# Prologue schedule across TensorE, ScalarE and VectorE: order of the x transposes, the hT hi/lo evacuation and the first weight units

A Trainium2 kernel in raw Bass, reviewed for correctness before it was run.

## The reference

~~~python
import jax, jax.numpy as jnp
from jax import lax
import numpy as np
D_MODEL = 2048
BATCH = 1
SEQ = 512
DEPTH = 1
D_MIX = D_MODEL
ATTN_WIDTH = D_MIX // 2
LRU_WIDTH = D_MIX - ATTN_WIDTH
ATTN_HEAD_DIM = 128
ATTN_HEADS = ATTN_WIDTH // ATTN_HEAD_DIM
LRU_BLOCKS = 8
LRU_BLOCK_W = LRU_WIDTH // LRU_BLOCKS
CONV_W = 4
LRU_C = 8.0
Q_BLOCK = 128
NORM_EPS = 1e-6
N_IN = 3 * ATTN_WIDTH + ATTN_HEADS + ATTN_WIDTH + LRU_WIDTH + LRU_WIDTH
SPLITS = (ATTN_WIDTH, 2 * ATTN_WIDTH, 3 * ATTN_WIDTH, 3 * ATTN_WIDTH + ATTN_HEADS,
          4 * ATTN_WIDTH + ATTN_HEADS, 4 * ATTN_WIDTH + ATTN_HEADS + LRU_WIDTH)
kernel_name = "hymba_fox_rglru_parallel_heads"
def _rmsnorm(x, g):
    x32 = x.astype(jnp.float32)
    y = x32 * lax.rsqrt(jnp.mean(x32 * x32, axis=-1, keepdims=True) + NORM_EPS)
    return (y * g.astype(jnp.float32)).astype(x.dtype)
def _forgetting_attention(q, k, v, log_f):
    B, S, H, Dh = q.shape
    qh = q.transpose(0, 2, 1, 3)
    kh = k.transpose(0, 2, 1, 3)
    vh = v.transpose(0, 2, 1, 3)
    c = jnp.cumsum(log_f, axis=1).transpose(0, 2, 1)
    kpos = jnp.arange(S)
    scale = ATTN_HEAD_DIM ** -0.5
    n_blocks = S // Q_BLOCK
    def block(i):
        start = i * Q_BLOCK
        qb = lax.dynamic_slice_in_dim(qh, start, Q_BLOCK, axis=2)
        cq = lax.dynamic_slice_in_dim(c, start, Q_BLOCK, axis=2)
        s = jnp.einsum('bhqd,bhkd->bhqk', qb, kh,
                       preferred_element_type=jnp.float32) * scale
        s = s + cq[..., :, None] - c[..., None, :]
        qpos = start + jnp.arange(Q_BLOCK)
        s = jnp.where(kpos[None, :] <= qpos[:, None], s, -jnp.inf)
        p = jax.nn.softmax(s, axis=-1)
        return jnp.einsum('bhqk,bhkd->bhqd', p.astype(vh.dtype), vh)
    out = lax.map(block, jnp.arange(n_blocks))
    return out.transpose(1, 0, 3, 2, 4).reshape(B, S, H * Dh)
def _causal_depthwise_conv(x, w, b):
    y = lax.conv_general_dilated(
        x, w[:, None, :].astype(x.dtype), window_strides=(1,),
        padding=[(CONV_W - 1, 0)], dimension_numbers=('NWC', 'WIO', 'NWC'),
        feature_group_count=x.shape[-1])
    return y + b.astype(x.dtype)
def _rg_lru(x, w_r, b_r, w_i, b_i, lam):
    B, S, C = x.shape
    xb = x.reshape(B, S, LRU_BLOCKS, LRU_BLOCK_W)
    r = jax.nn.sigmoid((jnp.einsum('bsnc,ncd->bsnd', xb, w_r).reshape(B, S, C) + b_r).astype(jnp.float32))
    i = jax.nn.sigmoid((jnp.einsum('bsnc,ncd->bsnd', xb, w_i).reshape(B, S, C) + b_i).astype(jnp.float32))
    log_a = -LRU_C * r * jax.nn.softplus(-lam.astype(jnp.float32))
    a = jnp.exp(log_a)
    mult = jnp.sqrt(-jnp.expm1(2.0 * log_a))
    u = mult * i * x.astype(jnp.float32)
    def combine(left, right):
        a1, b1 = left
        a2, b2 = right
        return a1 * a2, a2 * b1 + b2
    _, h = lax.associative_scan(combine, (a, u), axis=1)
    return h.astype(x.dtype)
def setup_inputs(seed: int = 0) -> dict:
    key = jax.random.key(seed)
    ks = jax.random.split(key, 16)
    f32 = jnp.float32
    x = jax.random.normal(ks[0], (BATCH, SEQ, D_MODEL), f32)
    norm_g = 1.0 + 0.01 * jax.random.normal(ks[1], (DEPTH, D_MODEL), f32)
    w_in = jax.random.normal(ks[2], (DEPTH, D_MODEL, N_IN), f32) * D_MODEL ** -0.5
    b_f = 2.0 + 0.5 * jax.random.normal(ks[3], (DEPTH, ATTN_HEADS), f32)
    conv_w = jax.random.normal(ks[4], (DEPTH, CONV_W, LRU_WIDTH), f32) * CONV_W ** -0.5
    conv_b = 0.01 * jax.random.normal(ks[5], (DEPTH, LRU_WIDTH), f32)
    w_rg = jax.random.normal(ks[6], (DEPTH, LRU_BLOCKS, LRU_BLOCK_W, LRU_BLOCK_W), f32) * LRU_BLOCK_W ** -0.5
    b_rg = 0.01 * jax.random.normal(ks[7], (DEPTH, LRU_WIDTH), f32)
    w_ig = jax.random.normal(ks[8], (DEPTH, LRU_BLOCKS, LRU_BLOCK_W, LRU_BLOCK_W), f32) * LRU_BLOCK_W ** -0.5
    b_ig = 0.01 * jax.random.normal(ks[9], (DEPTH, LRU_WIDTH), f32)
    a0 = jax.random.uniform(ks[10], (DEPTH, LRU_WIDTH), f32, minval=0.9, maxval=0.999)
    lru_lambda = jnp.log(a0) - jnp.log1p(-a0)
    attn_norm_g = 1.0 + 0.01 * jax.random.normal(ks[11], (DEPTH, ATTN_WIDTH), f32)
    lru_norm_g = 1.0 + 0.01 * jax.random.normal(ks[12], (DEPTH, LRU_WIDTH), f32)
    w_out = jax.random.normal(ks[13], (DEPTH, D_MIX, D_MODEL), f32) * D_MIX ** -0.5
    final_norm_g = 1.0 + 0.01 * jax.random.normal(ks[14], (D_MODEL,), f32)
    return {"x": x, "norm_g": norm_g, "w_in": w_in, "b_f": b_f, "conv_w": conv_w,
            "conv_b": conv_b, "w_rg": w_rg, "b_rg": b_rg, "w_ig": w_ig, "b_ig": b_ig,
            "lru_lambda": lru_lambda, "attn_norm_g": attn_norm_g, "lru_norm_g": lru_norm_g,
            "w_out": w_out, "final_norm_g": final_norm_g}
def reference(x, norm_g, w_in, b_f, conv_w, conv_b, w_rg, b_rg, w_ig, b_ig,
              lru_lambda, attn_norm_g, lru_norm_g, w_out, final_norm_g):
    B, S, _ = x.shape
    for l in range(DEPTH):
        h = _rmsnorm(x, norm_g[l])
        proj = jnp.einsum('bsd,dn->bsn', h, w_in[l])
        q, k, v, f_logit, z_attn, x_lru, z_lru = jnp.split(proj, SPLITS, axis=-1)
        log_f = jax.nn.log_sigmoid((f_logit + b_f[l]).astype(jnp.float32))
        attn = _forgetting_attention(q.reshape(B, S, ATTN_HEADS, ATTN_HEAD_DIM),
                                     k.reshape(B, S, ATTN_HEADS, ATTN_HEAD_DIM),
                                     v.reshape(B, S, ATTN_HEADS, ATTN_HEAD_DIM), log_f)
        attn = _rmsnorm(attn, attn_norm_g[l]) * jax.nn.silu(z_attn)
        u = _causal_depthwise_conv(x_lru, conv_w[l], conv_b[l])
        lru = _rg_lru(u, w_rg[l], b_rg[l], w_ig[l], b_ig[l], lru_lambda[l])
        lru = _rmsnorm(lru, lru_norm_g[l]) * jax.nn.silu(z_lru)
        mixed = jnp.concatenate([attn, lru], axis=-1)
        x = x + jnp.einsum('bsm,md->bsd', mixed, w_out[l])
    return _rmsnorm(x, final_norm_g)
_drawn_inputs = setup_inputs
def setup_inputs(seed=0):
    import zlib
    import numpy as np
    out = dict(_drawn_inputs(seed))
    spreads = {}
    factors = {'norm_g': 6.482,
     'conv_b': 16.832,
     'b_rg': 60.085,
     'b_ig': 54.901,
     'attn_norm_g': 64.0,
     'lru_norm_g': 64.0,
     'final_norm_g': 31.045}
    for name, (base, spread) in spreads.items():
        noise = np.random.default_rng([zlib.crc32(name.encode()), seed]).standard_normal(out[name].shape)
        drawn = base * np.exp(spread * noise) if base else spread * noise
        out[name] = __import__('jax').numpy.asarray(drawn.astype(out[name].dtype))
    for name, factor in factors.items():
        out[name] = (out[name] * factor).astype(out[name].dtype)
    return out
~~~

## The kernel before

This version passed the check below.

Parts that the change does not touch are left out, as marked.

~~~python
import concourse.bass as bass
from concourse import mybir
from contextlib import ExitStack
F32 = mybir.dt.float32
F32R = mybir.dt.float32r
ALU = mybir.AluOpType
ACT = mybir.ActivationFunctionType
AX_X = mybir.AxisListType.X
ds = bass.ds
P = 128
S = 512
TT = S // P
D = 2048
KC = D // P
W = D // 2
NH = W // P
EPS = 1e-6
SCALE = float(P) ** -0.5
LRU_C = 8.0
MASKED = -3.0e38
COL_Q, COL_K, COL_V = 0, W, 2 * W
COL_ZA = 3 * W + NH
COL_X = 4 * W + NH
COL_ZL = 5 * W + NH
RING = 4
CREDIT = RING
UCOLS = 1024
AHEAD = 3
VF = W + NH
A_GROUPS = 3
A_COLS = VF // A_GROUPS
A_FIRST = COL_V + (A_GROUPS - 1) * A_COLS
A_UNITS = 8
ROUNDS = 4
SLABS = 5
B_COLS = 2 * P
B_UNITS = 4
SLOTS = SLABS * B_UNITS
QUARTERS = 4
C_COLS = D // QUARTERS
C_UNITS = 8
N_A = A_GROUPS * A_UNITS
N_B = ROUNDS * SLOTS
N_C = QUARTERS * C_UNITS
B0 = N_A
C0 = N_A + N_B
TRI = [0, 128, 384, 768]
TRI_COLS = 1280
PT_AT = [0, 512, 1024, 896]
ATANH = [1.0 / 15, 1.0 / 13, 1.0 / 11, 1.0 / 9, 1.0 / 7, 1.0 / 5, 1.0 / 3]
V_CONVB, V_BR, V_BI, V_LAM, V_GA, V_GL, V_CONVW = range(7)
N_VEC = 10
def hybrid_layer(nc, x, norm_g, w_in, b_f, conv_w, conv_b, w_rg, b_rg, w_ig, b_ig, lru_lambda,
# ... lines 54 to 58 left out
    with ExitStack() as ctx:
# ... lines 60 to 72 left out
        def sem(name):
            return ctx.enter_context(nc.semaphore(name))
# ... lines 75 to 113 left out
        neg_c_dram = nc.dram_tensor("neg_c_dram", (NH, S), F32, kind="Internal").ap()
# ... lines 115 to 132 left out
        SPC = TT * NH + NH
# ... lines 134 to 148 left out
        bank = ctx.enter_context(nc.psum_tensor("bank", [P, 8, S], F32))
# ... lines 150 to 250 left out
        KIND_A, KIND_B, KIND_C = (2, A_COLS), (KC // B_UNITS, B_COLS), (2, C_COLS)
# ... lines 252 to 261 left out
                    "(k p) n -> p k n", p=P)).then_inc(raw_loaded[s], 16)
            for t in range(1, TT):
                for u in range(2 * t - 2, min(2 * t, RING)):
                    fetch(u, KIND_A, w_in2, 2 * P * u, A_FIRST)
                sp.dma_start(x_in[:, t, :], x_tiles[t]).then_inc(x_loaded[t], 16)
            for row, src in enumerate((conv_b, b_rg, b_ig, lru_lambda, attn_norm_g, lru_norm_g)):
                sp.dma_start(param_row[row * NH:(row + 1) * NH, :], src[0].rearrange("(n p) -> n p", p=P)
                             ).then_inc(params_loaded, 16)
            sp.dma_start(param_row[V_CONVW * NH:N_VEC * NH, :],
                         conv_w[0].rearrange("k (n p) -> (k n) p", p=P)).then_inc(params_loaded, 16)
            sp.dma_start(bf_all[:], b_f[0].partition_broadcast(P)).then_inc(params_loaded, 16)
            def load(n, s, kind, weights, row, col):
                wait_alone(sp, lo_ready, n + 1)
                fetch(s, kind, weights, row, col)
            for u in range(RING, A_UNITS):
                load(u, u % RING, KIND_A, w_in2, 2 * P * u, A_FIRST)
            with sp.Fori(1, A_GROUPS) as g:
                for u in range(A_UNITS):
                    load(g * A_UNITS + u, u % RING, KIND_A, w_in2, 2 * P * u,
                         A_FIRST - g * A_COLS)
            with sp.Fori(0, ROUNDS) as g:
                for s, col in enumerate((COL_K, COL_Q, COL_X, COL_ZL, COL_ZA)):
                    for u in range(B_UNITS):
                        load(g * SLOTS + (B0 + s * B_UNITS + u), u % RING, KIND_B,
                             w_in2, 4 * P * u, g * B_COLS + col)
                    if s == 1:
                        wait_alone(sp, gates_done, g * 2 + 1)
                        sp.dma_start(gate_w[:, 0:2, :], w_rg[0][ds(g * 2, 2)].rearrange("b c d -> c b d")
                                     ).then_inc(gate_w_loaded, 16)
                        sp.dma_start(gate_w[:, 2:4, :], w_ig[0][ds(g * 2, 2)].rearrange("b c d -> c b d")
                                     ).then_inc(gate_w_loaded, 16)
            with sp.Fori(0, QUARTERS) as q:
                for u in range(C_UNITS):
                    load(q * C_UNITS + (C0 + u), u % RING, KIND_C,
                         w_out2, 2 * P * u, q * C_COLS)
            for t in range(TT):
                for part, cols in enumerate((slice(0, D - C_COLS), slice(D - C_COLS, D))):
                    sp.wait_ge(y_final, 2 * t + part + 1)
                    sp.dma_start(out_tiles[t][:, cols], y[:, t, cols]).then_inc(stored, 16)
            sp.wait_ge(stored, 2 * 16 * TT)
        @block.tensor
        def _(pe):
            def three(dst, a_hi, a_lo, b_hi, b_lo, start, stop):
                nc.tensor.matmul(dst, a_hi, b_hi, start=start, stop=False)
                nc.tensor.matmul(dst, a_hi, b_lo, start=False, stop=False)
                return nc.tensor.matmul(dst, a_lo, b_hi, start=False, stop=stop)
            pe.sem_inc(gates_done, 1)
            def turn_x(t):
                for b in range(4):
                    pe.wait_ge(xn_ready, 2 * t + b // 2 + 1)
                    if t >= 1:
                        pe.wait_ge(h_lo_ready, 4 * (t - 1) + b + 1)
                    for j in range(4):
                        k = 4 * b + j
                        mm = nc.tensor.transpose(bank[:, 4 + b, j * P:(j + 1) * P],
                                                 x_in[:, t, k * P:(k + 1) * P], ident[:])
                    mm.then_inc(x_turned, 1)
            def wide(dst, k, t, s, kk, kind, start, stop):
                if kind is KIND_C and k < 2:
                    hi, lo = first_hi[:, k], first_lo[:, k]
                else:
                    hi, lo = hT_hi[:, k], hT_lo[:, k]
                tok = slice(t * P, (t + 1) * P)
                return three(dst, hi[:, tok], lo[:, tok], slot(w_hi, s, kind)[:, kk, :],
                             slot(w_lo, s, kind)[:, kk, :], start, stop)
            pe.wait_ge(consts_ready, 1)
            for b in range(4):
                cols = slice(b * S, (b + 1) * S)
                pe.wait_ge(gain_hi_ready, b + 1)
                nc.tensor.matmul(bank[:, b, :], ones_row[:, :], gain_hi[:, cols], start=True, stop=False)
                pe.wait_ge(gain_lo_ready, b + 1)
                nc.tensor.matmul(bank[:, b, :], ones_row[:, :], gain_lo[:, cols], start=False, stop=True
                                 ).then_inc(gain_spread, 1)
            turn_x(0)
            turn_x(1)
            for half in range(2):
                for t in range(TT):
                    if half == 0:
                        pe.wait_ge(gain_ready_act, 2)
                        pe.wait_ge(gain_ready_dve, 2)
                    for u in range(4 * half, 4 * half + 4):
                        pe.wait_ge(lo_ready, u + 1 + CREDIT)
                        pe.wait_ge(h_lo_ready, 4 * t + u // 2 + 1)
                        for kk in range(2):
                            k = 2 * u + kk
                            mm = wide(bank[:, t, 0:A_COLS], k, t, u % RING, kk, KIND_A, k == 0, k == KC - 1)
                            if k == KC - 1 and t < TT - 1:
                                mm.then_inc(v_done, 1)
                        if t == TT - 1:
                            mm.then_inc(unit_used, 1)
                    if half == 0 and t < TT - 2:
                        turn_x(t + 2)
                    if half == 0 and t == TT - 1:
                        pe.wait_ge(params_loaded, 16 * 8)
                        nc.tensor.transpose(bank[:, 4, 0:N_VEC * NH], param_row[:, :],
                                            ident[0:N_VEC * NH, 0:N_VEC * NH]).then_inc(params_turned, 1)
            with pe.Fori(1, A_GROUPS) as g:
                for u in range(A_UNITS):
                    pe.wait_ge(lo_ready, g * A_UNITS + (u + 1 + CREDIT))
                    for kk in range(2):
                        k = 2 * u + kk
                        for t in range(TT):
                            if k == 0:
                                pe.wait_ge((v_copied_act, v_copied_dve)[t % 2], g * 2 + (t // 2 - 1))
                            mm = wide(bank[:, t, 0:A_COLS], k, t, u % RING, kk, KIND_A, k == 0, k == KC - 1)
                            if k == KC - 1 and t < TT - 1:
                                mm.then_inc(v_done, 1)
                    mm.then_inc(unit_used, 1)
            pe.wait_ge(sp_ready, 1)
            for t in range(TT):
                mm = nc.tensor.transpose(bank[0:NH, 7, t * P:(t + 1) * P], softp[:, t * NH:(t + 1) * NH],
                                         ident[:])
            mm.then_inc(sp_turned, 1)
            nc.tensor.matmul(bank[:, 6, 0:TT * NH], upper[:, :], softp[:, 0:TT * NH], start=True, stop=False)
            for back in range(1, TT):
                mm = nc.tensor.matmul(bank[:, 6, back * NH:TT * NH], ones[:, :],
                                      softp[:, 0:(TT - back) * NH], start=False, stop=back == TT - 1)
            mm.then_inc(c_summed, 1)
            pe.wait_ge(v_copied_act, 2 * A_GROUPS)
            pe.wait_ge(v_copied_dve, 2 * A_GROUPS)
            def unit(g, u, b0):
                pe.wait_ge(lo_ready, g * SLOTS + (B0 + u + 1 + CREDIT))
                hi, lo = slot(w_hi, u % RING, KIND_B), slot(w_lo, u % RING, KIND_B)
                for kk in range(4):
                    k = (u % B_UNITS) * 4 + kk
                    for c in range(2):
                        ch = slice(c * P, (c + 1) * P)
                        mm = three(bank[:, b0 + c, :], hi[:, kk, ch], lo[:, kk, ch], hT_hi[:, k, :],
                                   hT_lo[:, k, :], k == 0, k == KC - 1)
                mm.then_inc(unit_used, 1)
            def scores(g, c):
                if c == 0:
                    pe.wait_ge(za_read, g * 2 + 1)
                    pe.wait_ge(neg_c_ready, 1)
                    pe.wait_ge(cq_copied, 1)
                pe.wait_ge(kq_ready, g * 4 + (3 + c))
                for i in range(TT):
                    if c == 1:
                        pe.wait_ge(score_read, g * 8 + (i + 1))
                    rows, keys = slice(i * P, (i + 1) * P), slice(0, (i + 1) * P)
                    mm = three(bank[:, 4 + i, keys], q_hi[:, c, rows], q_lo[:, c, rows], k_hi[:, c, keys],
                               k_lo[:, c, keys], True, True)
                    mm.then_inc(scores_done, 1)
            def turn_probs(g, c):
                pe.wait_ge(probs_ready, g * 2 + (c + 1))
                if c == 0:
                    pe.wait_ge(score_read, g * 8 + 8)
                else:
                    pe.wait_ge(pT_ready, g * 6 + 3)
                for b, tiles in ((4, (0,)), (5, (1, 3)), (6, (2,))):
                    for j in tiles:
                        for i in range(j, TT):
                            at = PT_AT[j] - 512 * (b - 4) + (i - j) * P
                            mm = nc.tensor.transpose(bank[:, b, at:at + P],
                                                     probs[:, c, TRI[i] + j * P:TRI[i] + (j + 1) * P],
                                                     ident[:])
                    mm.then_inc(probs_turned, 1)
            def values(g, c):
                pe.wait_ge(pT_ready, g * 6 + 3 * (c + 1))
                pe.wait_ge(vh_ready, g * 2 + (c + 1))
                if c == 1:
                    pe.wait_ge(pv_read, g * 2 + 1)
                for j in range(TT):
                    cols = slice(PT_AT[j], PT_AT[j] + S - j * P)
                    mm = three(bank[:, 7, j * P:S], vh_hi[:, j, :], vh_lo[:, j, :], pT_hi[:, cols],
                               pT_lo[:, cols], j == 0, j == TT - 1)
# ... lines 428 to 458 left out
            mm.then_inc(ssq_done, 1)
            def project(q, units, tiles):
                for u in units:
                    pe.wait_ge(lo_ready, q * C_UNITS + (C0 + u + 1 + CREDIT))
                    pe.wait_ge(mix_ready, 2 * u + 2)
                    half = u // (C_UNITS // 2)
                    for kk in range(2):
                        k = 2 * u + kk
                        first, last = k % NH == 0, k % NH == NH - 1
                        for t in tiles:
                            if first:
                                if half == 1 and t == 0:
                                    pe.wait_ge(za_read, 2 * ROUNDS + 1)
                                    pe.wait_ge(g_var, 1)
                                pe.wait_ge(y_read, q * 8 + (4 * half + t + 1))
                            mm = wide(bank[:, 4 * half + t, :], k, t, u % RING, kk, KIND_C, first, last)
                            if last and t < TT - 1:
                                mm.then_inc(y_done, 1)
                    if TT - 1 in tiles:
                        mm.then_inc(unit_used, 1)
            with pe.Fori(0, QUARTERS - 1) as q:
                project(q, range(C_UNITS), range(TT))
            project(QUARTERS - 1, range(C_UNITS // 2), range(TT))
            for t in range(TT):
                project(QUARTERS - 1, range(C_UNITS // 2, C_UNITS), (t,))
        @block.scalar
        def _(act):
            def activate(dst, src, f, **kw):
                return nc.scalar.activation(dst, src, f, **kw)
            def split_hi(n, s, cols, loads):
                act.wait_ge(raw_loaded[s], loads * 16)
                act.wait_ge(unit_used, n + 1)
                activate(w_hi[:, s, 0:cols], raw[:, s, 0:cols], ACT.Copy).then_inc(hi_ready, 1)
            act.sem_inc(unit_used, RING)
            act.dma_start(gain_row[:], norm_g).then_inc(gain_loaded, 16)
            act.wait_ge(ident_zero, 2)
            activate(rstd_x[:, 0:1], ones[:, 0:1], ACT.Sqrt).then_inc(table_loaded, 1)
            activate(ones_row[:], ones[0:1, :], ACT.Copy)
            act.wait_ge(table_loaded, 1)
            act.wait_ge(gain_loaded, 16)
            for b in range(4):
                cols = slice(b * S, (b + 1) * S)
                activate(gain_hi[:, cols], gain_row[:, cols], ACT.Copy).then_inc(gain_hi_ready, 1)
            def square_x(t):
                if t == 0:
                    act.wait_ge(x_half_loaded, 16)
                    activate(junk[:, 0:D // 2], x_in[:, 0, 0:D // 2], ACT.Square, accum_out=ms_x0[:]
                             ).then_inc(x_half_squared, 1)
                    act.wait_ge(x_loaded[t], 16)
                    activate(junk[:, D // 2:D], x_in[:, 0, D // 2:D], ACT.Square, accum_out=ms_x[:, 0:1]
                             ).then_inc(x_squared, 1)
                    return
                act.wait_ge(x_loaded[t], 16)
                act.wait_ge(x_half_squared, 1)
                act.wait_ge(x_squared, t)
                activate(junk[:], x_in[:, t, :], ACT.Square, accum_out=ms_x[:, t:t + 1]
                         ).then_inc(x_squared, 1)
            def std_x(t):
                act.wait_ge(x_var, t + 1)
                activate(rstd_x[:, t:t + 1], rstd_x[:, t:t + 1], ACT.Sqrt).then_inc(x_std, 1)
            def h_hi(t):
                for b in range(4):
                    act.wait_ge(x_turned, 4 * t + b + 1)
                    activate(hT_hi[:, 4 * b:4 * b + 4, t * P:(t + 1) * P],
                             bank[:, 4 + b, :].rearrange("p (k n) -> p k n", k=4), ACT.Copy).then_inc(h_hi_ready, 1)
            for t in range(TT):
                square_x(t)
                std_x(t)
                if t < 2:
                    split_hi(2 * t, 2 * t, 2 * A_COLS, 1)
                if t == 0:
                    for b in (2, 3):
                        act.wait_ge(gain_spread, b + 1)
                        activate(gain_in[:, b * S:(b + 1) * S], bank[:, b, :], ACT.Copy).then_inc(gain_ready_act, 1)
                if t >= 1:
                    h_hi(t - 1)
                if t < 2:
                    split_hi(2 * t + 1, 2 * t + 1, 2 * A_COLS, 1)
            h_hi(TT - 1)
            def split_ahead(n):
                split_hi(n, n % RING, 2 * A_COLS if n < N_A else UCOLS, n // RING + 1)
            def copy_v(g):
                col = (A_GROUPS - 1 - g) * A_COLS
                for t in (0, 2):
                    act.wait_ge(v_done, 3 * g + t + 1)
                    activate(v_raw[:, t, col:col + A_COLS], bank[:, t, 0:A_COLS], ACT.Copy
                             ).then_inc(v_copied_act, 1)
            for g in range(A_GROUPS):
                for u in range(A_UNITS):
                    n = g * A_UNITS + u + AHEAD
                    if g == 0 and u == A_UNITS - 1:
                        copy_v(g)
                    if n >= RING:
                        split_ahead(n)
                    if g == 1 and u == 0:
                        act.wait_ge(sp_neg, 1)
                        activate(sp_e[:], sp_e[:], ACT.Exp).then_inc(sp_exp, 1)
                if g > 0:
                    copy_v(g)
            def split_round(g, u):
                n = B0 + u + AHEAD
                split_hi(g * SLOTS + n, n % RING, UCOLS, g * SLABS + (n // RING + 1))
            def to_hi(g, dst, b0, slot_end):
                act.wait_ge(unit_used, g * SLOTS + (B0 + slot_end + RING))
                for c in range(2):
                    activate(dst[:, c, :], bank[:, b0 + c, :], ACT.Copy).then_inc(kq_hi_ready, 1)
            def bias_scores(g, c):
                for i in range(TT):
                    act.wait_ge(scores_done, g * 8 + (4 * c + i + 1))
                    activate(probs[:, c, TRI[i]:TRI[i] + (i + 1) * P], bank[:, 4 + i, 0:(i + 1) * P],
                             ACT.Identity, bias=cq[:, i, ds(g * 2 + c, 1)], scale=SCALE).then_inc(score_read, 1)
            def exp_scores(g, c):
                act.wait_ge(max_ready, g * 2 + (c + 1))
                for i in range(TT):
                    block_ = probs[:, c, TRI[i]:TRI[i] + (i + 1) * P]
                    activate(block_, block_, ACT.Exp, bias=row_max[:, c, i:i + 1],
                             accum_out=row_sum[:, c, i:i + 1]).then_inc(exp_done, 1)
            def pT_to_hi(g, c):
                for b, n in ((0, 512), (1, 512), (2, 256)):
                    act.wait_ge(probs_turned, g * 6 + (3 * c + b + 1))
                    activate(pT_hi[:, 512 * b:512 * b + n], bank[:, 4 + b, 0:n], ACT.Copy
                             ).then_inc(pT_hi_ready, 1)
            def head_v_hi(g, c):
                activate(vh_hi[:], v_raw[:, :, ds(g * 2 * P + c * P, P)], ACT.Copy
                         ).then_inc(vh_hi_ready, 1)
            def head_out(g, c):
                act.wait_ge(pv_done, g * 2 + (c + 1))
                activate(squares[:, c, :], bank[:, 7, :], ACT.Square).then_inc(squared, 1)
                activate(mix[:, ds(g * 2 + c, 1), :], bank[:, 7:8, :], ACT.Copy).then_inc(pv_read, 1)
            def column(vec, g, c):
                return param[:, ds(g * 2 + (vec * NH + c), 1)]
            act.wait_ge(c_summed, 1)
            activate(cq[:], bank[:, 6, 0:TT * NH].rearrange("p (t h) -> p t h", t=TT), ACT.Copy, scale=-1.0
                     ).then_inc(cq_copied, 1)
            act.wait_ge(cq_copied, 1)
            act.wait_ge(neg_c_ready, 1)
            act.dma_start(neg_c_dram, neg_c[:]).then_inc(neg_c_stored, 16)
            act.wait_ge(neg_c_stored, 16)
            with act.Fori(0, ROUNDS) as g:
                for u in range(SLOTS):
                    split_round(g, u)
                    if u == 1:
                        for c in range(2):
                            act.dma_start(neg_c_head[:, c, :], neg_c_dram[ds(g * 2 + c, 1), :].rearrange(
                                "o s -> (o s)").partition_broadcast(P)).then_inc(neg_c_loaded[c], 16)
                    if u == 4:
                        to_hi(g, k_hi, 0, 4)
                    if u == 8:
                        to_hi(g, q_hi, 2, 8)
                    if u == 9:
                        head_v_hi(g, 0)
                        bias_scores(g, 0)
                    if u == 10:
# ... lines 612 to 732 left out
            def mask(g, c):
                for i in range(TT):
                    wait_alone(pool, biased, g * 8 + (4 * c + i + 1))
                    at = TRI[i] + i * P
                    nc.gpsimd.affine_select(out=probs[:, c, at:at + P], in_=probs[:, c, at:at + P],
                                            compare_op=ALU.is_ge, fill=masked_fill, base=0,
                                            pattern=[[-1, P]], channel_multiplier=1).then_inc(masked, 1)
            def add_squares(g, group, c):
                pool.wait_ge(squared, g * 4 + (2 * group + c + 1))
                if c:
                    pool.wait_ge(sq_added, g * 4 + (2 * group + c))
                nc.gpsimd.tensor_tensor(sum_sq[:, group, :], sum_sq[:, group, :], squares[:, c, :],
                                        ALU.add).then_inc(sq_added, 1)
            masked_fill = nc.gpsimd.to_reg(MASKED)
            with pool.Fori(0, ROUNDS) as g:
                mask(g, 0)
                mask(g, 1)
                for group in range(2):
                    for c in range(2):
                        add_squares(g, group, c)
                pool.wait_ge(sq_added, g * 4 + 4)
            with pool.Fori(0, QUARTERS - 1) as q:
                pool.wait_ge(gout_loaded, 16)
                for t in range(TT):
                    pool.wait_ge(y_squared, q * TT + (t + 1))
                    chunk = y[:, t, ds(q * C_COLS, C_COLS)]
                    nc.gpsimd.tensor_tensor(chunk, chunk, gain_out[:, ds(q * C_COLS, C_COLS)], ALU.mult
                                            ).then_inc(y_gained, 1)
        @block.vector
        def _(dve):
            steps = [0]
            def step(ins):
                steps[0] += 1
                ins.then_inc(dve_step, 1)
                dve.wait_ge(dve_step, steps[0])
            def split_lo(n, s, cols):
                dve.wait_ge(hi_ready, n + 1)
                nc.vector.tensor_tensor(w_lo[:, s, 0:cols], raw[:, s, 0:cols], w_hi[:, s, 0:cols].bitcast(F32),
                                        ALU.subtract).then_inc(lo_ready, 1)
            def split_ahead(n):
                split_lo(n, n % RING, 2 * A_COLS if n < N_A else UCOLS)
            dve.sem_inc(lo_ready, CREDIT)
            dve.sem_inc(za_read, 1)
            dve.sem_inc(y_read, 8)
            def normalise(t):
                dve.wait_ge(x_squared, t + 1)
                if t == 0:
                    dve.wait_ge(x_half_squared, 1)
                    step(nc.vector.tensor_tensor(ms_x[:, 0:1], ms_x[:, 0:1], ms_x0[:], ALU.add))
                nc.vector.tensor_scalar(rstd_x[:, t:t + 1], ms_x[:, t:t + 1], 1.0 / D, EPS, ALU.mult,
                                        ALU.add).then_inc(x_var, 1)
                dve.wait_ge(x_std, t + 1)
                step(nc.vector.reciprocal(rstd_x[:, t:t + 1], rstd_x[:, t:t + 1]))
                for cols, gain_ready in ((slice(0, D // 2), gain_ready_dve), (slice(D // 2, D), gain_ready_act)):
                    dve.wait_ge(gain_ready, 2)
                    nc.vector.scalar_tensor_tensor(out=x_in[:, t, cols], in0=x_in[:, t, cols],
                                                   scalar=rstd_x[:, t:t + 1], in1=gain_in[:, cols],
                                                   op0=ALU.mult, op1=ALU.mult).then_inc(xn_ready, 1)
            def h_lo(t):
                for b in range(4):
                    dve.wait_ge(h_hi_ready, 4 * t + b + 1)
                    out_ = (slice(None), slice(4 * b, 4 * b + 4), slice(t * P, (t + 1) * P))
                    nc.vector.tensor_tensor(hT_lo[out_], bank[:, 4 + b, :].rearrange(
                        "p (k n) -> p k n", k=4), hT_hi[out_].bitcast(F32), ALU.subtract).then_inc(h_lo_ready, 1)
            for b in range(4):
                cols = slice(b * S, (b + 1) * S)
                dve.wait_ge(gain_hi_ready, b + 1)
                nc.vector.tensor_tensor(gain_lo[:, cols], gain_row[:, cols], gain_hi[:, cols].bitcast(F32),
                                        ALU.subtract).then_inc(gain_lo_ready, 1)
            for b in range(2):
                dve.wait_ge(gain_spread, b + 1)
                nc.vector.tensor_copy(gain_in[:, b * S:(b + 1) * S], bank[:, b, :]).then_inc(gain_ready_dve, 1)
            for t in range(TT):
                normalise(t)
                if t >= 1:
                    h_lo(t - 1)
            h_lo(TT - 1)
            def softplus_begin():
                dve.wait_ge(v_copied_act, 2)
                dve.wait_ge(v_copied_dve, 2)
                dve.wait_ge(params_turned, 1)
                step(nc.vector.tensor_copy(param[:], bank[:, 4, 0:N_VEC * NH]))
                for t in range(TT):
                    nc.vector.tensor_tensor(sp_in[:, t * NH:(t + 1) * NH], v_raw[:, t, W:W + NH], bf_all[:],
                                            ALU.add)
                step(nc.vector.tensor_copy(sp_in[:, TT * NH:SPC], param[:, V_LAM * NH:(V_LAM + 1) * NH]))
                nc.vector.scalar_tensor_tensor(out=sp_e[:], in0=sp_in[:], scalar=-1.0, in1=sp_in[:],
                                               op0=ALU.mult, op1=ALU.min).then_inc(sp_neg, 1)
            def softplus_end():
                dve.wait_ge(sp_exp, 1)
                step(nc.vector.tensor_scalar(sp_s[:], sp_e[:], 2.0, None, ALU.add))
                step(nc.vector.reciprocal(sp_s[:], sp_s[:]))
                step(nc.vector.tensor_tensor(sp_s[:], sp_s[:], sp_e[:], ALU.mult))
                step(nc.vector.tensor_tensor(sp_s2[:], sp_s[:], sp_s[:], ALU.mult))
                step(nc.vector.tensor_scalar(sp_q[:], sp_s2[:], ATANH[0], None, ALU.mult))
                for a in ATANH[1:]:
                    step(nc.vector.scalar_tensor_tensor(out=sp_q[:], in0=sp_q[:], scalar=a, in1=sp_s2[:],
                                                        op0=ALU.add, op1=ALU.mult))
                step(nc.vector.scalar_tensor_tensor(out=sp_q[:], in0=sp_q[:], scalar=1.0, in1=sp_s[:],
                                                    op0=ALU.add, op1=ALU.mult))
                step(nc.vector.tensor_scalar(sp_in[:], sp_in[:], -1.0, 0.0, ALU.mult, ALU.max))
                step(nc.vector.scalar_tensor_tensor(out=softp[:], in0=sp_q[:], scalar=2.0, in1=sp_in[:],
                                                    op0=ALU.mult, op1=ALU.add))
                nc.vector.tensor_scalar(s8[:], softp[:, TT * NH:SPC], LRU_C, None, ALU.mult)
                step(nc.vector.tensor_scalar(neg_s8[:], softp[:, TT * NH:SPC], -LRU_C, None, ALU.mult))
                dve.sem_inc(sp_ready, 1)
            def copy_v(g, tiles):
                col = (A_GROUPS - 1 - g) * A_COLS
                for t in tiles:
                    if t == 3:
                        dve.wait_ge(unit_used, (g + 1) * A_UNITS + RING)
                    else:
                        dve.wait_ge(v_done, 3 * g + t + 1)
                    nc.vector.tensor_copy(v_raw[:, t, col:col + A_COLS], bank[:, t, 0:A_COLS]
                                          ).then_inc(v_copied_dve, 1)
            for g in range(A_GROUPS):
                for u in range(A_UNITS):
                    n = g * A_UNITS + u + AHEAD
                    if g == 0 and u == A_UNITS - 1:
                        copy_v(g, (1,))
                    if n >= RING:
                        split_ahead(n)
                    if g == 1 and u == 0:
                        softplus_begin()
                    if g == 1 and u == 1:
                        softplus_end()
                copy_v(g, (1, 3) if g else (3,))
            dve.wait_ge(sp_turned, 1)
            step(nc.vector.memset(neg_c_head[0:NH, 0, :], 1.0))
            nc.vector.tensor_tensor_scan(neg_c[:], neg_c_head[0:NH, 0, :], bank[0:NH, 7, :], 0.0,
                                         ALU.mult, ALU.add).then_inc(neg_c_ready, 1)
            def to_lo(g, b0, hi, lo, first):
                for c in range(2):
                    dve.wait_ge(kq_hi_ready, g * 4 + (first + c + 1))
                    nc.vector.tensor_tensor(lo[:, c, :], bank[:, b0 + c, :], hi[:, c, :].bitcast(F32),
                                            ALU.subtract).then_inc(kq_ready, 1)
            def head_v_lo(g, c):
                dve.wait_ge(vh_hi_ready, g * 2 + (c + 1))
                nc.vector.tensor_tensor(vh_lo[:], v_raw[:, :, ds(g * 2 * P + c * P, P)],
                                        vh_hi[:].bitcast(F32), ALU.subtract).then_inc(vh_ready, 1)
            def bias_keys(g, c):
                dve.wait_ge(neg_c_loaded[c], g * 16 + 16)
                for i in range(TT):
                    dve.wait_ge(score_read, g * 8 + (4 * c + i + 1))
                    row = probs[:, c, TRI[i]:TRI[i] + (i + 1) * P]
                    nc.vector.tensor_tensor(row, row, neg_c_head[:, c, 0:(i + 1) * P], ALU.add
                                            ).then_inc(biased, 1)
                for i in range(TT):
                    dve.wait_ge(masked, g * 8 + (4 * c + i + 1))
                    nc.vector.reduce_max(row_sum[:, c, i:i + 1], probs[:, c, TRI[i]:TRI[i] + (i + 1) * P],
                                         AX_X).then_inc(row_maxed, 1)
# ... lines 884 to 991 left out
            def mix_lo(k):
                dve.wait_ge(mix_hi_ready, k + 1)
                nc.vector.tensor_tensor(hT_lo[:, k, :], mix[:, k, :], hT_hi[:, k, :].bitcast(F32),
                                        ALU.subtract).then_inc(mix_ready, 1)
            def add_half(q, half, tiles=range(TT)):
                for t in tiles:
                    if t == TT - 1:
                        dve.wait_ge(unit_used, q * C_UNITS + (C0 + (half + 1) * C_UNITS // 2 + RING))
                    else:
                        dve.wait_ge(y_done, q * 6 + (3 * half + t + 1))
                    chunk = y[:, t, ds(q * C_COLS, C_COLS)]
                    if half == 1:
                        dve.wait_ge(y_read, q * 8 + (8 + t + 1))
                    nc.vector.scalar_tensor_tensor(out=chunk, in0=bank[:, 4 * half + t, :],
                                                   scalar=rstd_g[:, 4 * half + t:4 * half + t + 1],
                                                   in1=chunk, op0=ALU.mult, op1=ALU.add).then_inc(y_read, 1)
            for u in range(C_UNITS):
# ... lines 1009 to 1055 left out
_INS = ['x', 'norm_g', 'w_in', 'b_f', 'conv_w', 'conv_b', 'w_rg', 'b_rg', 'w_ig', 'b_ig', 'lru_lambda',
        'attn_norm_g', 'lru_norm_g', 'w_out', 'final_norm_g']
def kernel(**inputs):
# ... lines 1059 to 1063 left out
    for name in _INS:
        a = np.ascontiguousarray(inputs[name])
        arrays[f"in_{name}_dram"] = a
        args.append(nc.dram_tensor(f"in_{name}_dram", a.shape, mybir.dt.from_np(a.dtype),
                                   kind="ExternalInput").ap())
    args.append(nc.dram_tensor("out_dram", inputs['x'].shape, F32, kind="ExternalOutput").ap())
# ... lines 1070 to 1073 left out
~~~

## The change

The change starts the first projection matmuls earlier. PE transposes only token tile 0 before it enters the first A group, and each later tile is transposed right after the matmuls of the tile before it. ScalarE evacuates the high part of tile 0 in its first trip, and VectorE makes each tile's low part right after it normalises that tile. Tile 0's `hT_hi`/`hT_lo` are therefore ready without waiting for tile 1's statistics.

~~~diff
--- before.py
+++ after.py
@@ -332,9 +332,8 @@
                 pe.wait_ge(gain_lo_ready, b + 1)
                 nc.tensor.matmul(bank[:, b, :], ones_row[:, :], gain_lo[:, cols], start=False, stop=True
                                  ).then_inc(gain_spread, 1)
             turn_x(0)
-            turn_x(1)
             for half in range(2):
                 for t in range(TT):
                     if half == 0:
                         pe.wait_ge(gain_ready_act, 2)
@@ -348,10 +347,10 @@
                             if k == KC - 1 and t < TT - 1:
                                 mm.then_inc(v_done, 1)
                         if t == TT - 1:
                             mm.then_inc(unit_used, 1)
-                    if half == 0 and t < TT - 2:
-                        turn_x(t + 2)
+                    if half == 0 and t < TT - 1:
+                        turn_x(t + 1)
                     if half == 0 and t == TT - 1:
                         pe.wait_ge(params_loaded, 16 * 8)
                         nc.tensor.transpose(bank[:, 4, 0:N_VEC * NH], param_row[:, :],
                                             ident[0:N_VEC * NH, 0:N_VEC * NH]).then_inc(params_turned, 1)
@@ -529,12 +528,12 @@
                 if t == 0:
                     for b in (2, 3):
                         act.wait_ge(gain_spread, b + 1)
                         activate(gain_in[:, b * S:(b + 1) * S], bank[:, b, :], ACT.Copy).then_inc(gain_ready_act, 1)
-                if t >= 1:
-                    h_hi(t - 1)
                 if t < 2:
                     split_hi(2 * t + 1, 2 * t + 1, 2 * A_COLS, 1)
+                if t != 1:
+                    h_hi(max(t - 1, 0))
             h_hi(TT - 1)
             def split_ahead(n):
                 split_hi(n, n % RING, 2 * A_COLS if n < N_A else UCOLS, n // RING + 1)
             def copy_v(g):
@@ -803,11 +802,9 @@
                 dve.wait_ge(gain_spread, b + 1)
                 nc.vector.tensor_copy(gain_in[:, b * S:(b + 1) * S], bank[:, b, :]).then_inc(gain_ready_dve, 1)
             for t in range(TT):
                 normalise(t)
-                if t >= 1:
-                    h_lo(t - 1)
-            h_lo(TT - 1)
+                h_lo(t)
             def softplus_begin():
                 dve.wait_ge(v_copied_act, 2)
                 dve.wait_ge(v_copied_dve, 2)
                 dve.wait_ge(params_turned, 1)
~~~

## The check

The check is the build for the chip, then a run in the instruction-level simulator with its race detector on. The run must end, and the outputs must be finite and agree with the reference within bounds. The ways it can end:

A. it passes
B. a data race: two accesses to the same memory (SBUF, PSUM or DRAM) that nothing orders, a PSUM bank conflict among them
C. a semaphore race: a wait that different increments can meet, or an increment or clear that is not ordered with a wait and can change what the wait sees
D. deadlock or hang: instructions wait on each other for ever, whether the build finds the cycle, the simulator stops, or the run times out
E. NaN or inf turns up in an output or on the way
F. wrong values: finite, but they differ from the reference by more than the check allows
G. a read of memory that was never written or still holds another tile's data, or an access out of bounds
H. the build refuses the kernel: no space, an operand or instruction that the hardware rules do not allow, or a check of the builder such as low-precision accumulation
I. the chip stops the program with an error

## The review, before the run

The diff reorders three in-order engine streams and changes no wait value. The main risk is therefore a cycle among the waits, so each stream is traced with its counts.

**New orders**
- PE: `turn_x(0)`, A matmuls t=0 (units 0–3), `turn_x(1)`, matmuls t=1, `turn_x(2)`, and so on.
- ACT, t=0: `square_x(0)`, `std_x(0)`, `split_hi(0)`, gain copies, `split_hi(1)`, `h_hi(0)`.
- ACT, t=1: `square_x(1)`, `std_x(1)`, `split_hi(2)`, `split_hi(3)`, and no `h_hi`, because of `if t != 1:`.
- ACT, t=2: `square_x(2)`, `std_x(2)`, and only then `h_hi(1)`.
- DVE: `normalise(0)`, `h_lo(0)`, `normalise(1)`, `h_lo(1)`, `normalise(2)`, and so on.

**Tile 0**
- `normalise(0)` needs `x_squared` 1, `x_std` 1 and both gain semaphores at 2. ACT supplies its share before `h_hi(0)`.
- `turn_x(0)` then raises `x_turned` to 4, `h_hi(0)` raises `h_hi_ready` to 4, and `h_lo(0)` raises `h_lo_ready` to 4. This closes.

**Tile 1**
- ACT runs `square_x(1)`, and DVE issues `x_var` 2 after `h_lo(0)`. `std_x(1)` follows and `xn_ready` reaches 4.
- PE's t=0 matmuls need units 0–3. ACT's splits of units 2 and 3 come in t=1, before any further wait on DVE. PE then runs `turn_x(1)` and `x_turned` reaches 8.

**Where it stops**
- DVE enters `h_lo(1)`: `dve.wait_ge(h_hi_ready, 4 * t + b + 1)` asks for 5. `h_hi(0)` gave 4, and the fifth increment comes only from `h_hi(1)`.
- On ACT, `h_hi(1)` is in trip t=2, after `std_x(2)`, which does `act.wait_ge(x_var, t + 1)`, that is, 3.
- The third `x_var` increment is in `normalise(2)`, which DVE reaches only after `h_lo(1)`.
- So ACT waits for DVE at `x_var` 3 while the count is 2, and DVE waits for ACT at `h_hi_ready` 5 while the count is 4.
- In the old order DVE ran `normalise(2)` before `h_lo(1)`, and ACT's `std_x(2)` passed. ACT still keeps `h_hi` one trip behind for t ≥ 2, while DVE no longer runs one tile ahead.
- No credit rescues it. The visible initial `sem_inc` calls cover `lo_ready`, `za_read`, `y_read`, `unit_used` and `gates_done`, not `x_var` or `h_hi_ready`.
- PE stalls at t=1 on `h_lo_ready` 5. SP stalls once `lo_ready` stops rising, since no unit beyond the first four is split.

**Checked and sound up to that point**
- Banks 4–7: PE rewrites bank 4+b for tile 1 only after `pe.wait_ge(h_lo_ready, 4 * (t - 1) + b + 1)`. DVE's read follows `h_hi_ready`, so ACT's read is covered too.
- Banks 0–3: the gain broadcast is read out before the first matmul, by `gain_ready_act` 2 and `gain_ready_dve` 2.
- `x_in`: each transpose waits for `xn_ready`, and both squares of tile 0 precede `normalise(0)`.
- `junk`: tile 0's two squares write disjoint halves, and each later square waits for `x_squared` and `x_half_squared`.
- Raw slots: units 0–3 are fetched without reuse, and later loads wait on `lo_ready`.
- Shapes, dtypes, matmul flags and arithmetic are unchanged, so the build has nothing new to refuse and the numerics have nothing new to lose.

The place that deserves the least trust is the pair `if t != 1: h_hi(max(t - 1, 0))` on ACT against `normalise(t); h_lo(t)` on DVE. The only escape would be an extra increment of `x_var` or `h_hi_ready` in the omitted lines. The exact counts in the old version make that implausible.

Chances: A 2%, B 1%, C 1%, D 94%, E 0.5%, F 0.5%, G 0.5%, H 0.3%, I 0.2%.

Forecast: D

## The result

The version deadlocked.

~~~text
DeadlockException: Deadlock detected!
simulate(): machine quiescent with 28 timeline(s) still parked — deadlock:
  core 0 I-152: parked on SemWait { wait: SyncWait { sync_type: semaphore, id: 133, ant_name: Some("lo_ready"), wait_mode: sem_ge_reg, wait_value: None, wait_reg: Some("SP_tmp_150") }, receive_overhead_ns: 0 }
  core 0 I-2361: parked on SemWait { wait: SyncWait { sync_type: semaphore, id: 125, ant_name: Some("x_var"), wait_mode: sem_ge_imm, wait_value: Some(3), wait_reg: None }, receive_overhead_ns: 8 }
  core 0 I-2363: parked on DeviceAcquire { device: Engine { engine: Activation, component: WAIT_STAGE }, role: OTHER, parts: DeviceParts { mask: 65535, mode: 0 } }
  core 0 I-2365: parked on DeviceAcquire { device: Engine { engine: Activation, component: WAIT_STAGE }, role: OTHER, parts: DeviceParts { mask: 65535, mode: 0 } }
  core 0 I-2367: parked on DeviceAcquire { device: Engine { engine: Activation, component: WAIT_STAGE }, role: OTHER, parts: DeviceParts { mask: 65535, mode: 0 } }
  core 0 I-2369: parked on DeviceAcquire { device: Engine { engine: Activation, component: WAIT_STAGE }, role: OTHER, parts: DeviceParts { mask: 65535, mode: 0 } }
  core 0 I-2372: parked on DeviceAcquire { device: Engine { engine: Activation, component: WAIT_STAGE }, role: OTHER, parts: DeviceParts { mask: 65535, mode: 0 } }
  core 0 I-3135: parked on SemWait { wait: SyncWait { sync_type: semaphore, id: 152, ant_name: Some("biased"), wait_mode: sem_ge_reg, wait_value: None, wait_reg: Some("Pool_tmp_3133") }, receive_overhead_ns: 8 }
  core 0 I-3287: parked on SemWait { wait: SyncWait { sync_type: semaphore, id: 129, ant_name: Some("h_hi_ready"), wait_mode: sem_ge_imm, wait_value: Some(5), wait_reg: None }, receive_overhead_ns: 7 }
  core 0 I-3289: parked on DeviceAcquire { device: Engine { engine: DVE, component: WAIT_STAGE }, role: OTHER, parts: DeviceParts { mask: 65535, mode: 0 } }
  core 0 I-3291: parked on DeviceAcquire { device: Engine { engine: DVE, component: WAIT_STAGE }, role: OTHER, parts: DeviceParts { mask: 65535, mode: 0 } }
  core 0 I-3293: parked on DeviceAcquire { device: Engine { engine: DVE, component: WAIT_STAGE }, role: OTHER, parts: DeviceParts { mask: 65535, mode: 0 } }
  core 0 I-3295: parked on DeviceAcquire { device: Engine { engine: DVE, component: WAIT_STAGE }, role: OTHER, parts: DeviceParts { mask: 65535, mode: 0 } }
  core 0 I-3297: parked on DeviceAcquire { device: Engine { engine: DVE, component: WAIT_STAGE }, role: OTHER, parts: DeviceParts { mask: 65535, mode: 0 } }
[cut]
~~~

## The repair

A later version passed the same check. Against the failing version:

~~~diff
--- before.py
+++ after.py
@@ -767,25 +767,26 @@
             def split_lo(n, s, cols):
                 dve.wait_ge(hi_ready, n + 1)
                 nc.vector.tensor_tensor(w_lo[:, s, 0:cols], raw[:, s, 0:cols], w_hi[:, s, 0:cols].bitcast(F32),
                                         ALU.subtract).then_inc(lo_ready, 1)
             def split_ahead(n):
                 split_lo(n, n % RING, 2 * A_COLS if n < N_A else UCOLS)
             dve.sem_inc(lo_ready, CREDIT)
             dve.sem_inc(za_read, 1)
             dve.sem_inc(y_read, 8)
-            def normalise(t):
+            def var_x(t):
                 dve.wait_ge(x_squared, t + 1)
                 if t == 0:
                     dve.wait_ge(x_half_squared, 1)
                     step(nc.vector.tensor_tensor(ms_x[:, 0:1], ms_x[:, 0:1], ms_x0[:], ALU.add))
                 nc.vector.tensor_scalar(rstd_x[:, t:t + 1], ms_x[:, t:t + 1], 1.0 / D, EPS, ALU.mult,
                                         ALU.add).then_inc(x_var, 1)
+            def normalise(t):
                 dve.wait_ge(x_std, t + 1)
                 step(nc.vector.reciprocal(rstd_x[:, t:t + 1], rstd_x[:, t:t + 1]))
                 for cols, gain_ready in ((slice(0, D // 2), gain_ready_dve), (slice(D // 2, D), gain_ready_act)):
                     dve.wait_ge(gain_ready, 2)
                     nc.vector.scalar_tensor_tensor(out=x_in[:, t, cols], in0=x_in[:, t, cols],
                                                    scalar=rstd_x[:, t:t + 1], in1=gain_in[:, cols],
                                                    op0=ALU.mult, op1=ALU.mult).then_inc(xn_ready, 1)
             def h_lo(t):
                 for b in range(4):
@@ -795,21 +796,26 @@
                         "p (k n) -> p k n", k=4), hT_hi[out_].bitcast(F32), ALU.subtract).then_inc(h_lo_ready, 1)
             for b in range(4):
                 cols = slice(b * S, (b + 1) * S)
                 dve.wait_ge(gain_hi_ready, b + 1)
                 nc.vector.tensor_tensor(gain_lo[:, cols], gain_row[:, cols], gain_hi[:, cols].bitcast(F32),
                                         ALU.subtract).then_inc(gain_lo_ready, 1)
             for b in range(2):
                 dve.wait_ge(gain_spread, b + 1)
                 nc.vector.tensor_copy(gain_in[:, b * S:(b + 1) * S], bank[:, b, :]).then_inc(gain_ready_dve, 1)
+            var_x(0)
             for t in range(TT):
                 normalise(t)
+                if 1 <= t < TT - 1:
+                    var_x(t + 1)
                 h_lo(t)
+                if t == 0:
+                    var_x(1)
             def softplus_begin():
                 dve.wait_ge(v_copied_act, 2)
                 dve.wait_ge(v_copied_dve, 2)
                 dve.wait_ge(params_turned, 1)
                 step(nc.vector.tensor_copy(param[:], bank[:, 4, 0:N_VEC * NH]))
                 for t in range(TT):
                     nc.vector.tensor_tensor(sp_in[:, t * NH:(t + 1) * NH], v_raw[:, t, W:W + NH], bf_all[:],
                                             ALU.add)
                 step(nc.vector.tensor_copy(sp_in[:, TT * NH:SPC], param[:, V_LAM * NH:(V_LAM + 1) * NH]))
~~~

## Which parts matter

Each of these was run through the same check:

- only the part of the repair at lines 783 to 783 (from `dve.wait_ge(x_std, t + 1)`) of the failing version: deadlocked, as before
- the repair without its part at lines 804 to 807 (from `for t in range(TT):`) of the failing version: deadlocked, as before

## Why

**The fault**

The cycle is between two in-order streams. Each is taken in code order.

- ScalarE (ACT), trip t=2: `square_x(2)` comes first, then `std_x(2)`. Its `act.wait_ge(x_var, t + 1)` asks for 3. After it comes `h_hi(1)`, from `h_hi(max(t - 1, 0))`, which brings `h_hi_ready` from 4 to 5 and beyond.
- VectorE (DVE): `normalise(0)`, `h_lo(0)`, `normalise(1)`, `h_lo(1)`, `normalise(2)`. The first wait in `h_lo(1)` is `dve.wait_ge(h_hi_ready, 4 * t + b + 1)`, which is 4·1+0+1 = 5. The third increment of `x_var` sits behind it, in `normalise(2)`.

When both engines arrive, `x_var` is 2 and `h_hi_ready` is 4. ACT waits at `std_x(2)` for an increment that DVE holds behind `h_lo(1)`. DVE waits at `h_lo(1)` for an increment that ACT holds behind `std_x(2)`.

These are the two immediate waits in the printed part of the message: `x_var` with `wait_value: Some(3)`, and `h_hi_ready` with `wait_value: Some(5)`. The waits name t=2 and t=1, b=0 by their values. The entries at the Activation and DVE `WAIT_STAGE` fit later instructions queued behind them. `lo_ready` on SP and `biased` on Pool fit engines downstream of the two. The list is cut, so PE's place is not shown.

**Which changed lines cause it**

The order `std_x(2)` before `h_hi(1)` already stood in the passing version. There DVE ran `normalise(2)` before `h_lo(1)`, so `x_var` reached 3. The new fact is the DVE line `h_lo(t)` directly after `normalise(t)`. On ACT, `if t != 1:` lets only tile 0 be evacuated in its own trip; later tiles still lag by one. The moved `turn_x` calls on PE stay in the repaired version and are not the fault.

**The repair**

It splits the variance step, which increments `x_var`, out of `normalise` as `var_x`. In the loop, `if 1 <= t < TT - 1:` with `var_x(t + 1)` puts `var_x(2)` before `h_lo(1)`, and `var_x(3)` before `h_lo(2)`. `var_x(2)` needs `x_squared` 3, which ACT posts before `std_x(2)`. Then `std_x(2)` passes, `h_hi(1)` runs, and `h_lo(1)` gets its 5. This removes the cycle; it does not hide it.

`var_x(0)` before the loop and `var_x(1)` after `h_lo(0)` are needed because `normalise` no longer contains the step. By reading, placing `var_x(1)` between `normalise(0)` and `h_lo(0)` would delay `h_lo(0)` until `square_x(1)`, a matter of timing. Placing it before `normalise(0)` would close another cycle: it waits for `x_squared` 2, ACT reaches `square_x(1)` after `h_hi(0)`, and `h_hi(0)` needs `normalise(0)` through `turn_x(0)` (neither was run).

**What the part runs show**

Both deadlocked, but their messages are not printed. By the code, neither isolates the order.

- With only the part at line 783, a second `def normalise(t):` replaces the first, so the variance half is never called. `std_x(0)` would then wait for `x_var` 1 for ever.
- Without the part at lines 804 to 807, `var_x` exists but nothing calls it, with the same outcome.

The runs show that the part at line 783 does not suffice alone and that the rest of the repair does not suffice without the loop part. They do not show which placement of `var_x` is the least that suffices.

A smaller repair, not run, would give DVE the same lag as ACT: after `normalise(t)`, `if t != 1: h_lo(max(t - 1, 0))`, and `h_lo(TT - 1)` after the loop. That would put `normalise(2)` before `h_lo(1)` again.

## On a chip

Yes. The waits are real semaphore waits in two in-order instruction streams, and the Trainium skill's "Debugging Trainium Hangs" lists an unsatisfiable set of semaphore waits among the causes of a kernel hang, which ends in an execution timeout. This rests on that page and on the code; no run on a chip is shown.

## The review in hindsight

The review was right, in both letter and cause. The deciding step was to write out the new order of each engine as a flat list and compare where a tile's `h_hi` and `h_lo` fall relative to the next tile's statistics: "So ACT waits for DVE at `x_var` 3 while the count is 2, and DVE waits for ACT at `h_hi_ready` 5 while the count is 4." The awaited values, 3 and 5, are the ones in the tool's message; the counts 2 and 4 follow from the code and are not printed there.

It also compared with the old order, noting that DVE used to run `normalise(2)` before `h_lo(1)`. That separates the new edge from the one that was always there. Checking the visible initial `sem_inc` calls for credits on the two semaphores closed the remaining way out as far as the printed lines go; the review named the omitted lines as what was left.

Its statement that PE stalls on `h_lo_ready` 5 follows from the code, but the printed list is cut before it could confirm that. No real flaw is found.

## What to carry to other kernels

When a change shifts the software-pipeline lag on one engine, write out the flat trip order of every engine that shares its semaphores and check that the lags still fit, for a middle trip as well as the first. A special case for the first tile can make trip 0 work while trip 1 closes a cycle. A helper that both posts an early result and waits for a late one, as `normalise` did, ties the early post to everything queued ahead of it; splitting it let the post move ahead of the blocking wait.
